# A change to a kernel

A Trainium2 kernel in raw Bass. Each change is traced through the code before it is run; then its result is given, and at the end why.

## The inputs

From the reference program:

~~~python
D_MODEL = 1024
BATCH = 1
SEQ = 1024
DEPTH = 1
DEC_BATCH = 1
DEC_SEQ = 256
PAST_LEN = 128
N_ATT_HEADS = 4
ATT_HEAD_DIM = 64
ATT_V_DIM = 2 * ATT_HEAD_DIM
ROT_DIM = ATT_HEAD_DIM // 4
ROPE_THETA = 500000.0
Q_BLOCK = 128
ATT_QK_W = N_ATT_HEADS * 2 * ATT_HEAD_DIM
ATT_V_W = N_ATT_HEADS * ATT_V_DIM
HY_WIDTH = 512
FILTER_EMB = 33
FILTER_HIDDEN = 64
DECAY_TARGET = 1e-2
FAST_DECAY_PCT = 0.3
SLOW_DECAY_PCT = 1.5
N_BRANCH = 2
IN_W = 2 * ATT_QK_W + ATT_V_W + 3 * HY_WIDTH + N_BRANCH * D_MODEL
N_MEM = 256
X_HEADS = 4
X_HEAD_DIM = D_MODEL // X_HEADS
N_EXPERTS = 16
EC_CAPACITY_FACTOR = 2
EXPERT_FF = 1024
EPS = 1e-6
kernel_name = "hybrid_diffattn_hyena_ec_encoder"
F32 = jnp.float32
~~~

The reference program's inputs, by name, type and shape:

~~~text
x_prompt: float32 [1, 1024, 1024]
x_sample: float32 [1, 256, 1024]
mem_prompt: float32 [1, 256, 1024]
mem_sample: float32 [1, 256, 1024]
norm_mix: float32 [1, 1024]
w_in: float32 [1, 1024, 5120]
lambda_q1: float32 [1, 64]
lambda_k1: float32 [1, 64]
lambda_q2: float32 [1, 64]
lambda_k2: float32 [1, 64]
subln: float32 [1, 128]
w_br_attn: float32 [1, 512, 1024]
hy_conv_w: float32 [1, 3, 1536]
hy_conv_b: float32 [1, 1536]
filt_w1: float32 [1, 33, 64]
filt_b1: float32 [1, 64]
filt_w2: float32 [1, 64, 64]
filt_b2: float32 [1, 64]
filt_w3: float32 [1, 64, 1024]
filt_freq: float32 [1, 64]
filt_bias: float32 [1, 512]
w_br_hyena: float32 [1, 512, 1024]
w_out: float32 [1, 1024, 1024]
norm_x: float32 [1, 1024]
norm_mem: float32 [1, 1024]
w_xq: float32 [1, 1024, 1024]
w_xkv: float32 [1, 1024, 2048]
w_xo: float32 [1, 1024, 1024]
norm_ffn: float32 [1, 1024]
w_router: float32 [1, 1024, 16]
w_exp_gate: float32 [1, 16, 1024, 1024]
w_exp_up: float32 [1, 16, 1024, 1024]
w_exp_down: float32 [1, 16, 1024, 1024]
norm_final: float32 [1024]
~~~

## The kernel

This version passes the check below. Parts that the changes do not touch are left out, as marked.

~~~python
from contextlib import ExitStack
import numpy as np
import concourse.bass as bass
from concourse import mybir
F32 = mybir.dt.float32
U32 = mybir.dt.uint32
BF16 = mybir.dt.bfloat16
ACT = mybir.ActivationFunctionType
ALU = mybir.AluOpType
AX = mybir.AxisListType
P = 128
D = 1024
KD = D // P
LP, LS = 1024, 256
T = LP + LS
NTP, NTS = LP // P, LS // P
NT = NTP + NTS
CHUNKS = [(0, 512), (512, 512), (1024, 256)]
# ... lines 19 to 25 left out
NMEM = 256
XH, XD = 4, 256
NE, FF = 16, 1024
CP, CS = 2 * LP // NE, 2 * LS // NE
CE = CP + CS
# ... lines 31 to 37 left out
V_MIX, V_X, V_MEM, V_FFN = 0, 8, 16, 24
V_CW, V_CB, V_FB, V_SUB, V_FREQ, V_B1, V_B2 = 32, 68, 80, 84, 85, 86, 87
NV = 88
def shape_tables():
# ... lines 42 to 82 left out
    return {
        "feat": feat, "decay": decay,
        "fwd_p": rows(tp), "fwd_s": rows(ts),
        "inv_p": rows(tp.transpose(0, 2, 1)[back] / LP), "inv_s": rows(ts.transpose(0, 2, 1)[back] / LS),
        "rope_cos": cos, "rope_sin": sin, "perm": perm, "ident": np.eye(P, dtype=f),
# ... lines 88 to 90 left out
        self.eng, self.sem, self.base, self.n = eng, sem, 0, 0
    def inc(self, ins):
        ins.then_inc(self.sem, 1)
        self.n += 1
    def value(self):
        return self.base + self.n
    def wait(self):
        self.eng.wait_ge(self.sem, self.base + self.n)
# ... lines 99 to 105 left out
mlp_mm  arg_ready sin_ready h_mm h_dve tap_abs sums_ready h_pool norm_mm invn_ready
dft_mm dft_act dft_dve x_in_0 x_in_1 x_in_2 norm_act root_rec xn_ready xn_tr ut_ready
hy_in_0 hy_in_1 hy_in_2 hy_mm raw_ready pad_zero  conv_done z_ready z_tr zt_ready
inv_mm  inv_used hz_ready wv_in v_mm v_ready lam_in  lam_sum lam_exp lam_ready
wq_in wk_in rope_in qk_mm raw_qk pm_mm  q_roped k_roped k_zero
s_mm  smax_ready exp_ready  w_ready w_tr wt_ready pv_mm o_ready
 sub_sum sub_root sub_ready sub_tr at_ready
# ... lines 113 to 119 stand in the diff
def encoder_kernel(nc, a, out_p, out_s):
    def rows_of(p, s, t, n):
        return (p if t < n else s)[(t % n) * P:(t % n + 1) * P, :]
    x_rows = [rows_of(a["x_prompt"][0], a["x_sample"][0], t, NTP) for t in range(NT)]
    out_rows = [rows_of(out_p[0], out_s[0], t, NTP) for t in range(NT)]
    mem_rows = [rows_of(a["mem_prompt"][0], a["mem_sample"][0], t, 2) for t in range(4)]
    w_in = a["w_in"][0]
    acc = nc.dram_tensor("residual_rows", [T, D], F32, kind="Internal").ap()
    hn = nc.dram_tensor("normed_rows", [T, D], F32, kind="Internal").ap()
    acc_quarters = acc.rearrange("t (j n) -> (t j) n", j=4)
    with ExitStack() as ctx:
        sem = {n: ctx.enter_context(nc.semaphore(n)) for n in SEMS}
        arena = ctx.enter_context(nc.sbuf_tensor("arena", [P, 204 * 256], F32))
        PS = ctx.enter_context(nc.psum_tensor("banks", [P, 8, 512], F32))
# ... lines 134 to 143 left out
        vec, ident, perm = small("vec", [P, NV]), small("ident_sb", [P, P]), small("perm_sb", [P, P])
# ... lines 145 to 150 left out
        rw = small("rw", [P, KD, NE])
# ... lines 152 to 164 left out
        HACC, HAB = at(186, 2, HY), at(192, 4, HY).rearrange("p (r s) c -> p r s c", r=2)
        XS = [at(182 + 4 * i, D) for i in range(3)]
        XN = [at(194 + 4 * i, D) for i in range(2)]
        SQJ = at(202, D // 2).bitcast(BF16)
        Z = at(40, HG, T)
# ... lines 170 to 175 left out
        V, AO, AT = at(80, NT, HY), at(60, NT, HY), at(100, HEADS, T)
        WV, COS, SIN = at(120, KD, HY), at(136, LP), at(140, LP)
        PP = [[at(120 + 8 * i + 4 * c, LP) for c in range(2)] for i in range(2)]
        WT = [at(144 + 4 * i, KD, P) for i in range(2)]
        WQ, WK = at(160, KD, P), at(164, KD, P)
        QKRAW, RT = [at(168, T), at(173, T)], at(178, T)
# ... lines 182 to 189 left out
        X = at(0, NT, D)
# ... lines 191 to 194 left out
        QX, KX = at(60, KD, T), at(140, KD, 2 * NMEM)
        XP, PT = [at(156 + 4 * i, XH, NMEM) for i in range(2)], [at(164 + 4 * i, 2 * XH, P) for i in range(2)]
        OT = at(100, KD, T)
        WXO = [at(40, KD, 512), at(140, KD, 512)]
        HT = at(60, KD, T)
        LG, AF = at(156, NT, NE), at(157, T)[0:NE]
        VAL, IDX = at(162, CE)[0:NE], at(163, CE)[0:NE].bitcast(U32)
        SLOT_I, SLOT_V = at(164, P + CS + P)[0:NE], at(166, P + CS + P)[0:NE]
        RM = at(168, 2, 16)
        WG, WU, WD = [at(0, KD, 512), at(32, KD, 512)], [at(16, KD, 512), at(48, KD, 512)], [at(64, KD, 512), at(80, KD, 512)]
        XE, XES = at(100, D), at(104, D)[0:CS]
        XET, HE = at(112, KD, CE), at(117, KD, CE)
# ... lines 207 to 212 left out
        def bank4(b):
            return PS[:, b, :].rearrange("p (a c) -> p a c", a=4)
        def wide(v, n):
            return v.unsqueeze(2).to_broadcast([v.shape[0], v.shape[1], n])
        def taps_at(r):
            before = 2 * r + (r > 0) + (r > NTP)
            return before + 2, before + 2 + (r in (0, NTP))
        def taps_summed(r):
            return 2 * (r + 1) - 1 - (r >= NTP)
# ... lines 222 to 224 left out
        N_X, N_MEM, N_FFN = NT, 2 * NT, 2 * NT + 4
        NORMED = N_FFN + NT
        tiles = [slice(t * P, (t + 1) * P) for t in range(NT)]
        def keys(i):
            return (0, LP) if i < NTP else (LP, LS)
        def w_blocks(i):
            return (2 * i if i < NTP else 2 * NTP + (i - NTP)), (2 if i < NTP else 1)
# ... lines 232 to 237 stand in the diff
        RAW_JOBS = [[(0, 0)], [(1, 0)], [(0, 1)], [(1, 1)], [(0, 2), (1, 2)]]
        TURN_JOBS = [[(0, 0)], [(1, 0)], [(1, 1)], [(0, 1)], [(0, 2), (1, 2)]]
        def job_bank(h, j):
            return 7 if h else j % 5
        def roped(h, j):
            done = [part for job in TURN_JOBS[:j] for part, _ in job]
            return 3 * h + done.count(0), 6 * h + 2 * done.count(1)
        block = ctx.enter_context(nc.Block())
        @block.sync
        def _(sp):
            sp.wait_ge(sem["vec_zero"], 1)
            n_vec = 0
            for row, v, r in ((V_MIX, a["norm_mix"], 8), (V_X, a["norm_x"], 8), (V_MEM, a["norm_mem"], 8),
                              (V_FFN, a["norm_ffn"], 8), (V_CB, a["hy_conv_b"], 12), (V_FB, a["filt_bias"], 4),
# ... lines 252 to 256 left out
            sp.dma_start(ident[:, :], a["ident"]).then_inc(sem["const_in"], 16)
# ... lines 258 to 265 left out
            sp.dma_start(rw[:, :, :], blocked(a["w_router"][0], 0, NE)).then_inc(sem["wr_in"], 16)
            sp.wait_ge(sem["norm_mm"], 1)
            for t in range(NT):
                if t >= 3:
                    sp.wait_ge(sem["xn_ready"], t - 2)
# ... lines 271 to 315 left out
            sp.dma_start(X[:, 0:NTP, :], a["x_prompt"][0].rearrange("(t p) d -> p t d", p=P)).then_inc(sem["xr_in"], 16)
            sp.dma_start(X[:, NTP:NT, :], a["x_sample"][0].rearrange("(t p) d -> p t d", p=P)).then_inc(sem["xr_in"], 16)
# ... lines 318 to 326 left out
            for m in (2, 3):
                sp.wait_ge(sem["xn_ready"], N_MEM + m - 1)
                sp.dma_start(MS[m % 2], mem_rows[m]).then_inc(sem[f"mem_in_{m % 2}"], 16)
            with sp.Fori(1, KD // 2) as c:
                for b in range(2):
                    sp.wait_ge(sem["xb_mm"], c * 8 + (4 * b - 4))
                    xq_load(c * 2 + b, b)
            sp.wait_ge(sem["xb_mm"], 4 * KD)
# ... lines 335 to 362 stand in the diff
            for t in range(0, NT, 2):
                sp.dma_start(at(4 * t, 2, D), acc[t * P:(t + 2) * P, :].rearrange("(t p) d -> p t d", p=P)).then_inc(sem[f"fin_in_{t // 2}"], 16)
            for t in range(NT):
                sp.wait_ge(sem["fin_ready"], t + 1)
                sp.dma_start(out_rows[t], FIN[t]).then_inc(sem["fin_out"], 16)
            sp.wait_ge(sem["fin_out"], 16 * NT)
        @block.gpsimd
        def _(pool):
            taps = Count(pool, sem["h_pool"])
            for r in range(NT):
                pool.wait_ge(sem["h_dve"], taps_at(r)[1])
                taps.inc(pool.tensor_tensor(SF[:, r, :], TAP[:, r % 2, 0, :], TAP[:, r % 2, 1, :], ALU.add))
                taps.inc(pool.tensor_tensor(DF[:, r, :], TAP[:, r % 2, 0, :], TAP[:, r % 2, 1, :], ALU.subtract))
            pool.wait_ge(sem["dft_mm"], 40)
            for n, v in enumerate(("lambda_q1", "lambda_k1", "lambda_q2", "lambda_k2")):
                pool.dma_start(LAMV[:, n, :], a[v].to_broadcast([P, DH])).then_inc(sem["lam_in"], 16)
            def gather(e, first):
                if not first:
# ... lines 381 to 384 left out
                if not first:
                    pool.wait_ge(sem["xe_tr"], e * 3)
                pool.wait_ge(sem["col_ready"], e * 2 + 2)
                pool.tensor_tensor(turn[:, :], ones[:, 0:1], ones[:, 0:1], ALU.mult)
                pool.indirect_dma_start(XE, None, hn, bass.IndirectOffsetOnAxis(ap=now_p[:, 0:1], axis=0)).then_inc(sem["gather_p"], 16)
                pool.indirect_dma_start(XES, None, hn, bass.IndirectOffsetOnAxis(ap=now_s[:, 0:1], axis=0)).then_inc(sem["gather_s"], 16)
            def scatter(e, first):
                if not first:
# ... lines 393 to 396 left out
                pool.wait_ge(sem["scol_ready"], e * 2 + 2)
                pool.wait_ge(sem["y_out"], e * 3 + 3)
                pool.tensor_tensor(turn[:, :], ones[:, 0:1], ones[:, 0:1], ALU.mult)
                pool.indirect_dma_start(acc, bass.IndirectOffsetOnAxis(ap=out_p_idx[:, 0:1], axis=0), YP, None,
                                        compute_op=ALU.add).then_inc(sem["scatter_p"], 16)
                pool.indirect_dma_start(acc_quarters, bass.IndirectOffsetOnAxis(ap=out_q_idx[:, 0:1], axis=0), YS, None,
                                        compute_op=ALU.add).then_inc(sem["scatter_s"], 16)
# ... lines 404 to 410 stand in the diff
            with pool.Fori(1, NE - 1) as e:
                gather(e + 1, False)
                scatter(e, False)
            scatter(NE - 1, False)
        @block.tensor
        def _(pe):
            def product(out, pairs):
                for n, (l, r) in enumerate(pairs):
                    last = pe.matmul(out, l, r, start=(n == 0), stop=(n == len(pairs) - 1))
                return last
            def wait(name, v):
                pe.wait_ge(sem[name], v)
            wait("vec_in", 16 * 11)
            wait("const_in", 32)
            pe.transpose(PS[:, 0, 0:NV], VROW[0:NV, :], ident[0:NV, 0:NV]).then_inc(sem["vec_tr"], 1)
            wait("feat_in", 64)
            wait("vec_ready", 1)
            for layer, (w, h) in enumerate(((W1F, FEAT), (W2F, H1))):
                if layer:
                    wait("sin_ready", 1)
                for n, (c0, cn) in enumerate(CHUNKS):
                    product(PS[:, n, 0:cn], [(w, h[:, c0:c0 + cn])]).then_inc(sem["mlp_mm"], 1)
            wait("sin_ready", 2)
            for r in range(NT):
# ... lines 435 to 437 left out
                product(PS[:, b, :], [(H2[:, tiles[r]], W3F[:, 0:HY])])
                product(PS[:, b + 1, :], [(H2[:, tiles[r]], W3F[:, HY:2 * HY])]).then_inc(sem["h_mm"], 1)
            wait("sums_ready", 1)
            for s in range(2):
                for g in range(HG):
                    last = product(PS[:, 0, 4 * s + g:4 * s + g + 1], [(HACC[:, s, tiles[g]], ones[:, 0:1])])
            last.then_inc(sem["norm_mm"], 1)
            def dft(q, even, odd):
# ... lines 446 to 449 left out
                for kind in (0, 2, 1, 3):
# ... lines 451 to 455 left out
                    product(PS[:, b + kind, :], pairs).then_inc(sem["dft_mm"], 1)
# ... lines 457 to 461 left out
            def turn_rows(q):
                wait("xn_ready", q + 1)
                for half in range(2):
                    if q >= 1:
                        wait("ut_ready", 2 * (q - 1) + half + 1)
                    for k in range(4):
                        last = pe.transpose(PS[:, 6 + half, k * P:(k + 1) * P], XN[q % 2][:, tiles[4 * half + k]], ident[:, :])
                    last.then_inc(sem["xn_tr"], 1)
# ... lines 470 to 477 left out
            def turn_z(g):
                wait("z_ready", g + 1)
                for part, (n0, n1) in enumerate(((0, 4), (4, 8), (8, 10))):
# ... lines 481 to 484 left out
                    for r in range(n0, n1):
                        base, odd = (256 * (r % 4), r // 4) if r < NTP else (LP, r - NTP)
                        last = pe.transpose(PS[:, 6 + part % 2, (r - n0) * P:(r - n0 + 1) * P],
                                            Z[:, g, base + odd:base + 256:2], ident[:, :])
                    last.then_inc(sem["z_tr"], 1)
# ... lines 490 to 504 left out
            for g in range(HG):
# ... lines 506 to 517 left out
                for odd in range(2):
                    last = product(PS[:, 5, odd * P:(odd + 1) * P],
                                   [(KS[:, 4, 2 * odd + s, tiles[g]], INVS[:, 2 * odd + s, :]) for s in range(2)])
                last.then_inc(sem["inv_mm"], 1)
            def project_job(h, j):
# ... lines 523 to 534 left out
                for n, (part, chunk) in enumerate(RAW_JOBS[j]):
                    c0, cn = CHUNKS[chunk]
                    last = product(PS[:, job_bank(h, j), n * cn:(n + 1) * cn],
                                   [((WQ, WK)[part][:, k, :], UT[:, k, c0:c0 + cn]) for k in range(KD)])
                last.then_inc(sem["qk_mm"], 1)
            def turn_job(h, j):
# ... lines 541 to 544 left out
                for n, (part, chunk) in enumerate(TURN_JOBS[j]):
                    c0, cn = CHUNKS[chunk]
                    last = product(PS[:, job_bank(h, j), n * cn:(n + 1) * cn], [(perm[:, :], QKRAW[part][:, c0:c0 + cn])])
                last.then_inc(sem["pm_mm"], 1)
            def scores(u):
# ... lines 550 to 556 left out
                for c, kk in enumerate(both):
                    if u >= 1:
                        wait("exp_ready", 2 * (u - 1) + c + 1)
                    for n in range(0, kn, 512):
                        m = min(512, kn - n)
                        last = product(PS[:, 2 * c + n // 512, 0:m], [(q[:, tiles[i]], kk[:, k0 + n:k0 + n + m])])
                    last.then_inc(sem["s_mm"], 1)
            def turn_map(u):
                before, groups = turned(u)
                wait("w_ready", u + 1)
                for g in range(groups):
                    if u >= 1:
                        wait("wt_ready", turned(u - 1)[0] + min(g + 1, turned(u - 1)[1]))
                    for m in range(4 * g, min(4 * g + 4, keys(u % NT)[1] // P)):
                        last = pe.transpose(PS[:, 4 + g, (m % 4) * P:(m % 4 + 1) * P], PP[u % 2][0][:, tiles[m]], ident[:, :])
                    last.then_inc(sem["w_tr"], 1)
            def values(u):
# ... lines 574 to 579 left out
                product(PS[:, 6, (u % 4) * P:(u % 4 + 1) * P],
                        [(WT[u % 2][:, m, :], V[:, k0 // P + m, tiles[h]]) for m in range(kn // P)]).then_inc(sem["pv_mm"], 1)
# ... lines 582 to 584 left out
            for t in range(NT):
                if t >= 2:
                    wait("v_ready", t - 1)
                product(PS[:, 6 + t % 2, :], [(UT[:, k, tiles[t]], WV[:, k, :]) for k in range(KD)]).then_inc(sem["v_mm"], 1)
# ... lines 589 to 615 left out
            for q in range(3 * HEADS):
# ... lines 617 to 619 left out
                for t in range(4 * n, min(4 * n + 4, NT)):
                    last = pe.transpose(PS[:, SUB_BANKS[q % 4], (t % 4) * P:(t % 4 + 1) * P], AO[:, t, tiles[h]], ident[:, :])
                last.then_inc(sem["sub_tr"], 1)
            wait("at_ready", 3 * HEADS)
            def merge(B, b, first):
                wait(f"mg_in_{b}", (B - b) * 32 + 64)
                wa, wh = MGW[b][2:]
                for n, (c0, cn) in enumerate(CHUNKS):
# ... lines 628 to 633 left out
                    product(PS[:, s + 3, 0:cn], [(wh[:, k, :], Z[:, k, c0:c0 + cn]) for k in range(HG)]).then_inc(sem["mg_mm"], 1)
# ... lines 635 to 642 left out
            for q in range(2 * NT):
# ... lines 644 to 646 left out
                product(PS[:, q % 6, :], [(MT[:, k, tiles[t]], WO[n][:, k, :]) for k in range(KD)]
                        ).then_inc(sem["wo_mm"], 1)
            for t in range(NT):
                turn_rows(N_X + t)
            for m in range(4):
                turn_rows(N_MEM + m)
            wait("ut_ready", 2 * N_FFN)
            wait("x1_ready", 2 * NT)
            wait("wxv_in", 16)
            for q in range(8):
# ... lines 657 to 659 left out
                product(PS[:, q % 6, :], [(MEMT[:, k, tiles[m]], WXV[:, k, n * 512:(n + 1) * 512]) for k in range(KD)]
                        ).then_inc(sem["vm_mm"], 1)
            def cross_project(B, b, first):
                wait(f"xb_in_{b}", (B - b) * 16 + 32)
                if first:
# ... lines 665 to 668 left out
                for n, (c0, cn) in enumerate(CHUNKS):
                    product(PS[:, 4 * b + n, 0:cn], [(XQW[b][:, k, :], U2T[:, k, c0:c0 + cn]) for k in range(KD)]
                            ).then_inc(sem["xb_mm"], 1)
                product(PS[:, 4 * b + 3, :], [(XKW[b][:, k, :], MEMT[:, k, :]) for k in range(KD)]).then_inc(sem["xb_mm"], 1)
            cross_project(0, 0, True)
            cross_project(1, 1, True)
            with pe.Fori(1, KD // 2) as c:
# ... lines 676 to 687 stand in the diff
                for half in range(2):
                    if i >= 1:
                        wait("pt_ready", 2 * (i - 1) + half + 1)
                    for o in range(4 * half, 4 * half + 4):
                        last = pe.transpose(PS[:, 4 + half, (o % 4) * P:(o % 4 + 1) * P],
# ... lines 693 to 699 stand in the diff
                        wait("ot_ready", 2 * (i - 1) + half + 1)
                    for o in range(4 * half, 4 * half + 4):
                        hx = o // 2
# ... lines 703 to 708 stand in the diff
            for i in range(NT):
                if i + 1 < NT:
# ... lines 711 to 740 stand in the diff
            pe.transpose(PS[:, 4, 2 * NE:3 * NE], SLOT_I[:, P + CS:2 * P + CS], ident[0:NE, 0:NE])
            pe.transpose(PS[:, 4, 3 * NE:4 * NE], SLOT_V[:, 0:P], ident[0:NE, 0:NE])
            pe.transpose(PS[:, 4, 4 * NE:5 * NE], SLOT_V[:, P + CS:2 * P + CS], ident[0:NE, 0:NE]).then_inc(sem["idx_tr"], 1)
            def turn_slots(e, first):
                wait("gather_p", e * 16 + 16)
                wait("gather_s", e * 16 + 16)
                if not first:
                    wait("xet_ready", e * 3)
                for half in range(2):
                    for k in range(4 * half, 4 * half + 4):
                        last = pe.transpose(PS[:, 3 + half, (k % 4) * P:(k % 4 + 1) * P], XE[:, tiles[k]], ident[:, :])
                    last.then_inc(sem["xe_tr"], 1)
                for k in range(KD):
                    last = pe.transpose(PS[:, 5, k * CS:(k + 1) * CS], XES[:, tiles[k]], ident[0:CS, 0:CS])
                last.then_inc(sem["xe_tr"], 1)
            def gate_up(e, first):
                wait("xet_ready", e * 3 + 3)
                for f in range(FF // P):
# ... lines 759 to 761 left out
                    if not (first and f < 3):
                        wait("he_ready", e * 8 + (f - 2))
                    for part, w in enumerate((WG, WU)):
                        last = product(PS[:, f % 3, part * CE:(part + 1) * CE],
                                       [(w[f // 4][:, k, tiles[f % 4]], XET[:, k, :]) for k in range(KD)])
                    last.then_inc(sem["gu_mm"], 1)
            def down(e, first, last_one):
                wait("he_ready", e * 8 + 8)
                if not first:
                    wait("y_out", e * 3)
                for n in range(2):
                    wait(f"ed{n}", e * 16 + 16)
                    product(PS[:, 6 + n, :], [(HE[:, f, 0:CP], WD[n][:, f, :]) for f in range(FF // P)]).then_inc(sem["dn_mm"], 1)
                if not last_one:
                    wait("xet_ready", e * 3 + 6)
                for f in range(FF // P):
                    for j in range(4):
                        last = pe.matmul(PS[CS * j:CS * (j + 1), 5, 0:256], HE[:, f, CP:CE],
                                         WD[j // 2][:, f, (j % 2) * 256:(j % 2 + 1) * 256],
                                         start=(f == 0), stop=(f == FF // P - 1), tile_position=(0, CS * j))
                last.then_inc(sem["dn_mm"], 1)
# ... lines 783 to 794 left out
        def _(act):
# ... lines 796 to 823 left out
            def raw_out(b, raw, first_bank):
                for n, off in enumerate((1, 513, LP + 3)):
                    cn = CHUNKS[n][1]
                    act.wait_ge(sem["hy_mm"], 3 * b + n + 1)
                    last = act.copy(raw[:, off:off + cn], PS[:, first_bank + n, 0:cn])
                last.then_inc(sem["raw_ready"], 1)
            def z_out(g):
                for part, (n0, n1) in enumerate(((0, 4), (4, 8), (8, 10))):
                    act.wait_ge(sem["z_tr"], 3 * g + part + 1)
                    act.copy(ZT[:, n0:n1, tiles[g]], bank4(6 + part % 2)[:, 0:n1 - n0, :]).then_inc(sem["zt_ready"], 1)
# ... lines 834 to 848 left out
            act.activation(lam[:, 2:4], lam[:, 0:2], ACT.Exp).then_inc(sem["lam_exp"], 1)
            def raw_out_job(h, j):
# ... lines 851 to 854 left out
                for n, (part, chunk) in enumerate(RAW_JOBS[j]):
                    c0, cn = CHUNKS[chunk]
                    last = act.copy(QKRAW[part][:, c0:c0 + cn], PS[:, job_bank(h, j), n * cn:(n + 1) * cn])
                last.then_inc(sem["raw_qk"], 1)
# ... lines 859 to 867 left out
            def maps(u):
                before, groups = turned(u)
                for g in range(groups):
# ... lines 871 to 874 left out
                    act.copy(WT[u % 2][:, 4 * g:4 * g + m, :], bank4(4 + g)[:, 0:m, :]).then_inc(sem["wt_ready"], 1)
# ... lines 876 to 889 left out
            def gates_out(B, b, first):
                for n, (c0, cn) in enumerate(CHUNKS):
# ... lines 892 to 895 left out
                    for part in range(2):
                        act.activation(SG[:, s, part, 0:cn], PS[:, 4 * s + part, 0:cn], ACT.Sigmoid).then_inc(sem["mg_sig"], 1)
# ... lines 898 to 902 left out
            for t in range(NT):
                act.wait_ge(sem["x1_ready"], 2 * t + 2)
                normed(N_X + t, X[:, t, :])
# ... lines 906 to 908 left out
            def queries_out(B, b):
                for n, (c0, cn) in enumerate(CHUNKS):
                    act.wait_ge(sem["xb_mm"], B * 4 + (n + 1))
                    act.copy(QX[:, bass.ds(B, 1), c0:c0 + cn].rearrange("p a n -> p (a n)"), PS[:, 4 * b + n, 0:cn]).then_inc(sem["q_ready"], 1)
# ... lines 913 to 917 left out
            def cross_exps(i):
# ... lines 919 to 921 left out
                for hx in range(XH):
                    act.activation(XP[i % 2][:, hx, :], PS[:, 2 * (i % 2) + hx // 2, (hx % 2) * NMEM:(hx % 2 + 1) * NMEM],
                                   ACT.Exp, bias=att[:, i % 2, 1, hx:hx + 1], scale=XD ** -0.5,
                                   accum_out=att[:, i % 2, 2, hx:hx + 1]).then_inc(sem["xexp_ready"], 1)
            cross_exps(0)
            for i in range(NT):
                if i + 1 < NT:
                    cross_exps(i + 1)
                for half in range(2):
                    act.wait_ge(sem["xp_tr"], 2 * i + half + 1)
                    if i >= 2:
# ... lines 933 to 942 stand in the diff
                    if not (first and f < 2):
                        act.wait_ge(sem["he_ready"], e * 8 + (f - 1))
                    act.activation(SL[:, f % 2, :], PS[:, f % 3, 0:CE], ACT.Silu).then_inc(sem["silu_ready"], 1)
            silus(0, True)
            with act.Fori(1, NE) as e:
                silus(e, False)
# ... lines 949 to 957 left out
        def _(dve):
# ... lines 959 to 965 left out
            c = step = Count(dve, sem["dve_step"])
            for layer, vb in enumerate((V_B1, V_B2)):
                if layer:
                    dve.wait_ge(sem["sin_ready"], 1)
                for n, (c0, cn) in enumerate(CHUNKS):
                    dve.wait_ge(sem["mlp_mm"], 3 * layer + n + 1)
                    c.inc(dve.tensor_scalar(ARG[:, c0:c0 + cn], PS[:, n, 0:cn], vec[:, vb:vb + 1], vec[:, V_FREQ:V_FREQ + 1],
                                            ALU.add, ALU.mult))
# ... lines 974 to 984 left out
            for r in range(NT):
# ... lines 986 to 1001 left out
                else:
                    for side in range(2):
                        step.wait()
                        step.inc(dve.tensor_tensor(into, HAB[:, r % 2, side, :], into, ALU.add))
            step.wait()
            dve.memset(lam[:, :], 0.0).then_inc(sem["sums_ready"], 1)
            dve.wait_ge(sem["norm_mm"], 1)
            dve.reciprocal(invn[:, :, :].rearrange("p a b -> p (a b)"), PS[:, 0, 0:2 * HG]).then_inc(sem["invn_ready"], 1)
# ... lines 1010 to 1028 left out
            def scaled(q, src, stored):
                dve.wait_ge(sem["norm_act"], 2 * q + 2)
                col = slice(q % 16, q % 16 + 1)
                dve.reciprocal(stat[:, 2, col], stat[:, 1, col]).then_inc(sem["root_rec"], 1)
                if q >= 2:
                    dve.wait_ge(sem["xn_tr"], 2 * (q - 1))
                if stored and q >= N_FFN + 2:
                    dve.wait_ge(sem[f"hn_out_{q % 2}"], 16 * ((q - N_FFN) // 2))
                dve.wait_ge(sem["root_rec"], q + 1)
                dve.tensor_scalar(XN[q % 2], src, stat[:, 2, col], None, ALU.mult).then_inc(sem["xn_ready"], 1)
            def rows_in(q, dst, t, gain):
                for half in range(2):
                    dve.wait_ge(sem["xn_tr"], 2 * q + half + 1)
                    g = vec[:, gain + 4 * half:gain + 4 * half + 4]
                    dve.tensor_tensor(dst[:, 4 * half:4 * half + 4, tiles[t]], bank4(6 + half), wide(g, P), ALU.mult).then_inc(sem["ut_ready"], 1)
            def norm_stage(q0, n, src, dst, gain, stored=False):
                scaled(q0, src(0), stored)
                for t in range(n):
                    if t + 1 < n:
                        scaled(q0 + t + 1, src(t + 1), stored)
                    rows_in(q0 + t, dst, t, gain)
            dve.wait_ge(sem["dft_mm"], 20)
            norm_stage(0, NT, lambda t: XS[t % 3], UT, V_MIX)
            conv, done = step, Count(dve, sem["conv_done"])
# ... lines 1053 to 1092 left out
            for g in range(HG):
# ... lines 1094 to 1097 left out
                for odd in range(2):
                    for s, bank, c0, c1, o, n in ((0, 3 + odd, 0, 512, 0, LP), (1, 5, odd * P, (odd + 1) * P, LP, LS)):
                        dst = Z[:, g, o + odd:o + n:2]
# ... lines 1101 to 1126 left out
            def rotate(h, j):
                q, k0, k1 = QK[h % 2]
                dve.wait_ge(sem["pm_mm"], 5 * h + j + 1)
                for n, (part, chunk) in enumerate(TURN_JOBS[j]):
# ... lines 1131 to 1134 left out
                    c0, cn = CHUNKS[chunk]
# ... lines 1136 to 1139 left out
                    step.wait()
                    if part == 0:
                        dve.tensor_tensor(q[:, cols], raw, RT[:, cols], ALU.add).then_inc(sem["q_roped"], 1)
                    else:
                        dve.tensor_tensor(k0[0:DH, cols], raw[0:DH, :], RT[0:DH, cols], ALU.add).then_inc(sem["k_roped"], 1)
                        dve.tensor_tensor(k1[DH:P, cols], raw[DH:P, :], RT[DH:P, cols], ALU.add).then_inc(sem["k_roped"], 1)
            def maxima(u):
                kn = keys(u % NT)[1]
                for c in range(2):
# ... lines 1149 to 1151 left out
                    step.wait()
                    dve.tensor_scalar(att[:, u % 2, 1, c:c + 1], att[:, u % 2, 0, c:c + 1], -(DH ** -0.5), None,
                                      ALU.mult).then_inc(sem["smax_ready"], 1)
            def output(u):
                h, i = u // NT, u % NT
                dve.wait_ge(sem["pv_mm"], u + 1)
                dve.tensor_scalar(AO[:, i, tiles[h]], PS[:, 6, (u % 4) * P:(u % 4 + 1) * P], att[:, u % 2, 3, 0:1], None,
                                  ALU.mult).then_inc(sem["o_ready"], 1)
            def mixed(u):
# ... lines 1161 to 1166 left out
                step.wait()
                step.inc(dve.tensor_scalar(r[:, 3, 2:3], r[:, 2, 0:1], r[:, 3, 1:2], lam[:, 0:1], ALU.mult, ALU.mult))
                step.wait()
                dve.scalar_tensor_tensor(PP[u % 2][0][:, 0:kn], PP[u % 2][1][:, 0:kn], r[:, 3, 2:3], PP[u % 2][0][:, 0:kn],
                                         ALU.mult, ALU.add).then_inc(sem["w_ready"], 1)
# ... lines 1172 to 1188 left out
            dve.tensor_reduce(sub[:, 0, :], SQ.rearrange("p t (h v) -> p (t h) v", h=HEADS), AX.X, ALU.add).then_inc(sem["sub_sum"], 1)
# ... lines 1190 to 1192 left out
            dve.tensor_tensor(heads, heads, wide(sub[:, 2, :], DV), ALU.mult).then_inc(sem["sub_ready"], 1)
            for q in range(3 * HEADS):
                h, n = q // 3, q % 3
                c0, cn = CHUNKS[n]
                dve.wait_ge(sem["sub_tr"], q + 1)
                dve.tensor_scalar(AT[:, h, c0:c0 + cn], PS[:, SUB_BANKS[q % 4], 0:cn], vec[:, V_SUB:V_SUB + 1], 1.0 - LAM_INIT,
                                  ALU.mult, ALU.mult).then_inc(sem["at_ready"], 1)
            mg = step
            def merged(B, b):
                for n, (c0, cn) in enumerate(CHUNKS):
                    s = (b + n) % 2
                    dve.wait_ge(sem["mg_sig"], B * 6 + (2 * n + 2))
                    for part in range(2):
                        mg.inc(dve.tensor_tensor(TM[:, s, part, 0:cn], SG[:, s, part, 0:cn], PS[:, 4 * s + 2 + part, 0:cn], ALU.mult))
                    mg.wait()
                    dve.tensor_tensor(MT[:, bass.ds(B, 1), c0:c0 + cn].rearrange("p a n -> p (a n)"), TM[:, s, 0, 0:cn], TM[:, s, 1, 0:cn],
                                      ALU.add).then_inc(sem["m_ready"], 1)
# ... lines 1210 to 1217 left out
            for q in range(2 * NT):
                t, n = q // 2, q % 2
                dve.wait_ge(sem["wo_mm"], q + 1)
                dst = X[:, t, n * 512:(n + 1) * 512]
                dve.tensor_tensor(dst, PS[:, q % 6, :], dst, ALU.add).then_inc(sem["x1_ready"], 1)
            norm_stage(N_X, NT, lambda t: X[:, t, :], U2T, V_X)
            norm_stage(N_MEM, 4, lambda m: MS[m % 2], MEMT, V_MEM)
# ... lines 1225 to 1228 left out
            def keys_out(B, b):
                dve.wait_ge(sem["xb_mm"], B * 4 + 4)
                dve.tensor_copy(KX[:, bass.ds(B, 1), :].rearrange("p a n -> p (a n)"), PS[:, 4 * b + 3, :]).then_inc(sem["xk_ready"], 1)
            keys_out(0, 0)
            keys_out(1, 1)
            with dve.Fori(1, KD // 2) as cc:
                for b in range(2):
                    keys_out(cc * 2 + b, b)
            xmax = xp = step
# ... lines 1238 to 1244 stand in the diff
                if i >= 1:
                    dve.wait_ge(sem["xp_ready"], i)
                s = PS[:, 2 * (i % 2):2 * (i % 2) + 2, :].rearrange("p b (h m) -> p (b h) m", h=2)
                xmax.inc(dve.tensor_reduce(r[:, 0, :], s, AX.X, ALU.max))
                xmax.wait()
                dve.tensor_scalar(r[:, 1, :], r[:, 0, :], -(XD ** -0.5), None, ALU.mult).then_inc(sem["xmax_ready"], 1)
                dve.wait_ge(sem["xexp_ready"], 4 * i + 4)
                xp.inc(dve.reciprocal(r[:, 3, :], r[:, 2, :]))
                xp.wait()
                dve.tensor_tensor(XP[i % 2], XP[i % 2], wide(r[:, 3, :], NMEM), ALU.mult).then_inc(sem["xp_ready"], 1)
                if i >= 2:
# ... lines 1256 to 1294 stand in the diff
            c.inc(dve.tensor_scalar(SLOT_I[:, CP:CE], SLOT_I[:, CP:CE], float(LP), None, ALU.add))
            c.inc(dve.tensor_copy(SLOT_V[:, 0:CP], VAL[:, 0:CP]))
            c.wait()
            for j in range(4):
                o = CE + CS * j
                c.inc(dve.tensor_scalar(SLOT_I[:, o:o + CS], SLOT_I[:, CP:CE], 4.0, float(j), ALU.mult, ALU.add))
                c.inc(dve.tensor_copy(SLOT_V[:, o:o + CS], VAL[:, CP:CE]))
            c.wait()
            dve.memset(RM[:, :, :], 0.0).then_inc(sem["slots_ready"], 1)
            dve.wait_ge(sem["idx_tr"], 1)
            dve.tensor_copy(idx_p[:, :], PS[:, 4, 0:NE]).then_inc(sem["idx_ready"], 1)
            dve.tensor_copy(idx_s[:, :], PS[0:CS, 4, NE:2 * NE]).then_inc(sem["idx_ready"], 1)
            dve.tensor_copy(idx_q[:, :], PS[:, 4, 2 * NE:3 * NE]).then_inc(sem["idx_ready"], 1)
            for s in range(2):
                dve.tensor_copy(gates[:, s, :], PS[:, 4, (3 + s) * NE:(4 + s) * NE]).then_inc(sem["idx_ready"], 1)
            dve.wait_ge(sem["idx_ready"], 5)
            def slots_in(e):
                dve.wait_ge(sem["xe_tr"], e * 3 + 3)
                for half in range(2):
                    g = vec[:, V_FFN + 4 * half:V_FFN + 4 * half + 4]
                    dve.tensor_tensor(XET[:, 4 * half:4 * half + 4, 0:CP], bank4(3 + half), wide(g, P), ALU.mult).then_inc(sem["xet_ready"], 1)
                dve.tensor_tensor(XET[:, :, CP:CE], PS[:, 5, 0:KD * CS].rearrange("p (k s) -> p k s", k=KD),
                                  wide(vec[:, V_FFN:V_FFN + KD], CS), ALU.mult).then_inc(sem["xet_ready"], 1)
            def hidden(e):
                for f in range(FF // P):
                    dve.wait_ge(sem["silu_ready"], e * 8 + (f + 1))
                    dve.tensor_tensor(HE[:, f, :], SL[:, f % 2, :], PS[:, f % 3, CE:2 * CE], ALU.mult).then_inc(sem["he_ready"], 1)
            def results(e, first):
                if not first:
                    dve.wait_ge(sem["scatter_p"], e * 16)
                    dve.wait_ge(sem["scatter_s"], e * 16)
                for n in range(2):
                    dve.wait_ge(sem["dn_mm"], e * 3 + (n + 1))
                    dve.tensor_scalar(YP[:, n * 512:(n + 1) * 512], PS[:, 6 + n, :], gates[:, 0, bass.ds(e, 1)], None,
                                      ALU.mult).then_inc(sem["y_out"], 1)
                dve.wait_ge(sem["dn_mm"], e * 3 + 3)
                dve.tensor_scalar(YS, PS[:, 5, 0:256], gates[:, 1, bass.ds(e, 1)], None, ALU.mult).then_inc(sem["y_out"], 1)
# ... lines 1332 to 1342 left out
            for t in range(NT):
                dve.wait_ge(sem["fin_act"], 2 * t + 2)
                dve.reciprocal(stat[:, 2, t:t + 1], stat[:, 1, t:t + 1]).then_inc(sem["fin_rec"], 1)
                dve.wait_ge(sem["fin_rec"], t + 1)
                dve.scalar_tensor_tensor(FIN[t], FIN[t], stat[:, 2, t:t + 1], GROW, ALU.mult, ALU.mult).then_inc(sem["fin_ready"], 1)
# ... lines 1348 to 1364 left out
~~~

## The check

Each version is built for the chip and then run in the instruction-level simulator with its race detector on. The run must end, and the outputs must be finite and agree with the reference within bounds. A version can fail by a data race, a semaphore race, a deadlock, NaN or inf, wrong values, a read of memory that it has not written, or a refusal by the build. The simulator fills memory that was never written with NaN and refuses most reads of bytes that still belong to an earlier tile. The race detector takes semaphore waits and drains, with what follows from them, as order. Queue order serves between TensorE's matmuls and transposes, except in the row-tile case below; on another engine it does not order a compute instruction's write after an earlier compute instruction's read, whatever the distance. It also counts as data races, when nothing orders them, two engines on one PSUM bank and 32-partition quadrant, reads included; two matmuls from different row tiles of one tiling mode into one bank and quadrant; and two Pool instructions in which different Q7 cores both read or both write the same 16 partitions, the cores being counted from each operand's start partition. A wait on an engine's compute instruction covers its earlier compute instructions. Most reads of SBUF or PSUM bytes last written under another tensor's name are refused, padding included.

## Change 1, to the kernel above

~~~diff
--- before.py
+++ after.py
@@ -113,7 +113,7 @@
 mg_in_0 mg_in_1 mg_mm mg_sig  m_ready wo_in xr_in wo_mm x1_ready
 mem_in_0 mem_in_1 wxv_in vm_mm vm_ready xb_in_0 xb_in_1 xb_mm q_ready xk_ready
 xs_mm  xmax_ready xexp_ready  xp_ready xp_tr pt_ready xo_mm ot_ready
-wx_in_0 wx_in_1 xo2_mm x2_ready acc_out hn_out_0 hn_out_1 wr_in rt_mm  rt_low rt_exp aff_ready aff_tr
+wx_in_0 wx_in_1 xo2_mm x2_ready acc_out acc_out_s hn_out_0 hn_out_1 wr_in rt_mm  rt_low rt_exp aff_ready aff_tr
  slots_ready idx_tr idx_ready eg0 eu0 eg1 eu1 ed0 ed1 col_ready gather_p gather_s xe_tr xet_ready
 gu_mm silu_ready he_ready scol_ready dn_mm y_out scatter_p scatter_s gain_in
 fin_act fin_rec fin_ready fin_out""".split() + [f"fin_in_{t}" for t in range(NT // 2)]
@@ -232,6 +232,12 @@
         W_HEAD = 2 * NTP + NTS
         SUB_BANKS = (2, 3, 6, 7)
         UNITS = HEADS * NT
+        XORDER = list(range(NTP, NT)) + list(range(NTP))
+        XO_JOBS = [(t, n) for n in range(2) for t in range(4)] + [(t, n) for t in range(4, NT) for n in range(2)]
+        X2_AT = [XO_JOBS.index((t, 1)) + 1 for t in range(NT)]
+        XO_PROMPT = 2 * NTP
+        def xo_bank(q):
+            return q % 4 if q < XO_PROMPT else q % 2
         def turned(u):
             before, groups = w_blocks(u % NT)
             return W_HEAD * (u // NT) + before, groups
@@ -335,28 +341,34 @@
             sp.dma_start(WXO[0], blocked(a["w_xo"][0], 0, 512)).then_inc(sem["wx_in_0"], 16)
             sp.wait_ge(sem["xs_mm"], NT)
             sp.dma_start(WXO[1], blocked(a["w_xo"][0], 512, 512)).then_inc(sem["wx_in_1"], 16)
-            for t in range(NT):
-                sp.wait_ge(sem["x2_ready"], NT + t + 1)
-                sp.dma_start(acc[tiles[t], :], X[:, t, :]).then_inc(sem["acc_out"], 16)
-                sp.wait_ge(sem["xn_ready"], N_FFN + t + 1)
-                sp.dma_start(hn[tiles[t], :], XN[t % 2]).then_inc(sem[f"hn_out_{t % 2}"], 16)
-            sp.wait_ge(sem["acc_out"], 16 * NT)
-            sp.wait_ge(sem["rt_mm"], NT)
-            def expert_load(e, first):
+            def expert_halves(e, first, which):
                 halves = (("eg0", WG[0], "w_exp_gate", 0), ("eu0", WU[0], "w_exp_up", 0),
                           ("eg1", WG[1], "w_exp_gate", 512), ("eu1", WU[1], "w_exp_up", 512),
                           ("ed0", WD[0], "w_exp_down", 0), ("ed1", WD[1], "w_exp_down", 512))
-                for n, (s, dst, w, c0) in enumerate(halves):
+                for n in which:
+                    s, dst, w, c0 = halves[n]
                     if not first and n in (0, 2):
                         sp.wait_ge(sem["gu_mm"], e * 8 + (2 * n - 4))
                     if not first and n == 4:
                         sp.wait_ge(sem["dn_mm"], e * 3)
                     src = a[w][0][bass.ds(e, 1), :, c0:c0 + 512].rearrange("e (k p) c -> p (e k) c", p=P)
                     sp.dma_start(dst, src).then_inc(sem[s], 16)
-            expert_load(0, True)
+            for t in range(NT):
+                sp.wait_ge(sem["x2_ready"], X2_AT[t])
+                s = "acc_out" if t < NTP else "acc_out_s"
+                sp.dma_start(acc[tiles[t], :], X[:, t, :]).then_inc(sem[s], 16)
+                sp.wait_ge(sem["xn_ready"], N_FFN + t + 1)
+                sp.dma_start(hn[tiles[t], :], XN[t % 2]).then_inc(sem[f"hn_out_{t % 2}"], 16)
+                if t == NTP - 1:
+                    sp.wait_ge(sem["acc_out"], 16 * NTP)
+                    expert_halves(0, True, (0, 1))
+            sp.wait_ge(sem["acc_out_s"], 16 * NTS)
+            sp.wait_ge(sem["xo2_mm"], 2 * NT)
+            sp.wait_ge(sem["rt_mm"], NT)
+            expert_halves(0, True, (2, 3, 4, 5))
             sp.dma_start(GROW, a["norm_final"].unsqueeze(0).to_broadcast([P, D])).then_inc(sem["gain_in"], 16)
             with sp.Fori(1, NE) as e:
-                expert_load(e, False)
+                expert_halves(e, False, range(6))
             sp.wait_ge(sem["gu_mm"], 8 * NE)
             sp.wait_ge(sem["scatter_p"], 16 * NE)
             sp.wait_ge(sem["scatter_s"], 16 * NE)
@@ -404,7 +416,8 @@
             pool.wait_ge(sem["idx_ready"], 5)
             pool.wait_ge(sem["hn_out_0"], 16 * NT // 2)
             pool.wait_ge(sem["hn_out_1"], 16 * NT // 2)
-            pool.wait_ge(sem["acc_out"], 16 * NT)
+            pool.wait_ge(sem["acc_out"], 16 * NTP)
+            pool.wait_ge(sem["acc_out_s"], 16 * NTS)
             gather(0, True)
             gather(1, False)
             scatter(0, True)
@@ -676,12 +689,13 @@
                 for b in range(2):
                     cross_project(c * 2 + b, b, False)
             def cross_scores(i):
-                m0 = 0 if i < NTP else NMEM
+                t = XORDER[i]
+                m0 = 0 if t < NTP else NMEM
                 if i >= 2:
                     wait("xexp_ready", 4 * (i - 1))
                 for hx in range(XH):
                     last = product(PS[:, 2 * (i % 2) + hx // 2, (hx % 2) * NMEM:(hx % 2 + 1) * NMEM],
-                                   [(QX[:, 2 * hx + j, tiles[i]], KX[:, 2 * hx + j, m0:m0 + NMEM]) for j in range(2)])
+                                   [(QX[:, 2 * hx + j, tiles[t]], KX[:, 2 * hx + j, m0:m0 + NMEM]) for j in range(2)])
                 last.then_inc(sem["xs_mm"], 1)
             def cross_turn(i):
                 wait("xp_ready", i + 1)
@@ -693,7 +707,7 @@
                                             XP[i % 2][:, o // 2, (o % 2) * P:(o % 2 + 1) * P], ident[:, :])
                     last.then_inc(sem["xp_tr"], 1)
             def cross_values(i):
-                m0 = 0 if i < NTP else 2
+                m0 = 0 if XORDER[i] < NTP else 2
                 wait("pt_ready", 2 * i + 2)
                 for half in range(2):
                     if i >= 1:
@@ -703,6 +717,13 @@
                         last = product(PS[:, 6 + half, (o % 4) * P:(o % 4 + 1) * P],
                                        [(VM[:, m0 + j, tiles[o]], PT[i % 2][:, 2 * hx + j, :]) for j in range(2)])
                     last.then_inc(sem["xo_mm"], 1)
+            def cross_project_out(q):
+                t, n = XO_JOBS[q]
+                wait(f"wx_in_{n}", 16)
+                wait("ot_ready", 2 * XORDER.index(t) + 2)
+                if q >= 4:
+                    wait("x2_ready", q - 3 if q < XO_PROMPT + 2 else q - 1)
+                product(PS[:, xo_bank(q), :], [(OT[:, k, tiles[t]], WXO[n][:, k, :]) for k in range(KD)]).then_inc(sem["xo2_mm"], 1)
             wait("q_ready", 3 * KD)
             wait("xk_ready", KD)
             cross_scores(0)
@@ -711,30 +732,40 @@
                     cross_scores(i + 1)
                 if i >= 1:
                     cross_values(i - 1)
+                if i == NT - 1:
+                    cross_project_out(0)
                 cross_turn(i)
+            cross_project_out(1)
             cross_values(NT - 1)
-            wait("ot_ready", 2 * NT)
-            for q in range(2 * NT):
-                n, t = q // NT, q % NT
-                if q % NT == 0:
-                    wait(f"wx_in_{n}", 16)
-                if q >= 6:
-                    wait("x2_ready", q - 5)
-                product(PS[:, q % 6, :], [(OT[:, k, tiles[t]], WXO[n][:, k, :]) for k in range(KD)]).then_inc(sem["xo2_mm"], 1)
             def route(t):
                 wait("ut_ready", 2 * (N_FFN + t) + 2)
-                product(PS[:, 0, t * NE:(t + 1) * NE], [(HT[:, k, tiles[t]], rw[:, k, :]) for k in range(KD)]).then_inc(sem["rt_mm"], 1)
-            wait("x2_ready", 2 * NT)
+                product(PS[:, 4, t * NE:(t + 1) * NE], [(HT[:, k, tiles[t]], rw[:, k, :]) for k in range(KD)]).then_inc(sem["rt_mm"], 1)
+            def turn_affinities(t0, n, bank):
+                for t in range(t0, t0 + n):
+                    m = t - t0
+                    last = pe.transpose(PS[0:NE, bank + m // 4, (m % 4) * P:(m % 4 + 1) * P], LG[:, t, :], ident[:, :])
+                last.then_inc(sem["aff_tr"], 1)
             wait("wr_in", 16)
-            for t in range(NT):
-                turn_rows(N_FFN + t)
-                if t >= 1:
-                    route(t - 1)
+            for q in range(2, XO_PROMPT):
+                cross_project_out(q)
+                if q in X2_AT:
+                    turn_rows(N_FFN + X2_AT.index(q))
+                if q - 1 in X2_AT:
+                    route(X2_AT.index(q - 1))
+            turn_rows(N_FFN + NTP - 1)
+            route(NTP - 1)
+            wait("aff_ready", 1)
+            turn_affinities(0, NTP, 2)
+            for q in range(XO_PROMPT, 2 * NT):
+                cross_project_out(q)
+                if q in X2_AT:
+                    turn_rows(N_FFN + X2_AT.index(q))
+                if q - 1 in X2_AT:
+                    route(X2_AT.index(q - 1))
+            turn_rows(N_FFN + NT - 1)
             route(NT - 1)
-            wait("aff_ready", 1)
-            for t in range(NT):
-                last = pe.transpose(PS[0:NE, 1 + t // 4, (t % 4) * P:(t % 4 + 1) * P], LG[:, t, :], ident[:, :])
-            last.then_inc(sem["aff_tr"], 1)
+            wait("aff_ready", 2)
+            turn_affinities(NTP, NTS, 5)
             wait("slots_ready", 1)
             pe.transpose(PS[:, 4, 0:NE], SLOT_I[:, 0:P], ident[0:NE, 0:NE])
             pe.transpose(PS[0:CS, 4, NE:2 * NE], SLOT_I[:, P:P + CS], ident[0:NE, 0:NE])
@@ -933,10 +964,13 @@
                         act.wait_ge(sem["xo_mm"], 2 * (i - 1))
                     act.copy(PT[i % 2][:, 4 * half:4 * half + 4, :], bank4(4 + half)).then_inc(sem["pt_ready"], 1)
             for t in range(NT):
-                act.wait_ge(sem["x2_ready"], NT + t + 1)
+                act.wait_ge(sem["x2_ready"], X2_AT[t])
                 normed(N_FFN + t, X[:, t, :])
-            act.wait_ge(sem["rt_low"], 1)
-            act.activation(LG, LG, ACT.Exp).then_inc(sem["rt_exp"], 1)
+                if t == NTP - 1:
+                    act.wait_ge(sem["rt_low"], 1)
+                    act.activation(LG[:, 0:NTP, :], LG[:, 0:NTP, :], ACT.Exp).then_inc(sem["rt_exp"], 1)
+            act.wait_ge(sem["rt_low"], 2)
+            act.activation(LG[:, NTP:NT, :], LG[:, NTP:NT, :], ACT.Exp).then_inc(sem["rt_exp"], 1)
             def silus(e, first):
                 for f in range(FF // P):
                     act.wait_ge(sem["gu_mm"], e * 8 + (f + 1))
@@ -1238,7 +1272,7 @@
             def cross_out(i):
                 for half in range(2):
                     dve.wait_ge(sem["xo_mm"], 2 * i + half + 1)
-                    dve.tensor_copy(OT[:, 4 * half:4 * half + 4, tiles[i]], bank4(6 + half)).then_inc(sem["ot_ready"], 1)
+                    dve.tensor_copy(OT[:, 4 * half:4 * half + 4, tiles[XORDER[i]]], bank4(6 + half)).then_inc(sem["ot_ready"], 1)
             for i in range(NT):
                 r = att[:, i % 2, :, :]
                 dve.wait_ge(sem["xs_mm"], i + 1)
@@ -1256,39 +1290,58 @@
                     cross_out(i - 2)
             cross_out(NT - 2)
             cross_out(NT - 1)
-            for q in range(2 * NT):
-                n, t = q // NT, q % NT
+            def second_residual(q):
+                t, n = XO_JOBS[q]
                 dve.wait_ge(sem["xo2_mm"], q + 1)
                 dst = X[:, t, n * 512:(n + 1) * 512]
-                dve.tensor_tensor(dst, PS[:, q % 6, :], dst, ALU.add).then_inc(sem["x2_ready"], 1)
-            norm_stage(N_FFN, NT, lambda t: X[:, t, :], HT, V_FFN, stored=True)
+                dve.tensor_tensor(dst, PS[:, xo_bank(q), :], dst, ALU.add).then_inc(sem["x2_ready"], 1)
+            def normed_tile(t):
+                scaled(N_FFN + t, X[:, t, :], True)
+                rows_in(N_FFN + t, HT, t, V_FFN)
             c = step
-            dve.wait_ge(sem["rt_mm"], NT)
-            logits = PS[:, 0, 0:NT * NE].rearrange("p (t e) -> p t e", e=NE)
-            c.inc(dve.tensor_reduce(RM[:, 0, 0:NT], logits, AX.X, ALU.max))
-            c.wait()
-            dve.tensor_tensor(LG, logits, wide(RM[:, 0, 0:NT], NE), ALU.subtract).then_inc(sem["rt_low"], 1)
-            dve.wait_ge(sem["rt_exp"], 1)
-            c.inc(dve.tensor_reduce(RM[:, 1, 0:NT], LG, AX.X, ALU.add))
-            c.wait()
-            c.inc(dve.reciprocal(RM[:, 0, 0:NT], RM[:, 1, 0:NT]))
-            c.wait()
-            dve.tensor_tensor(LG, LG, wide(RM[:, 0, 0:NT], NE), ALU.mult).then_inc(sem["aff_ready"], 1)
-            c = step
-            dve.wait_ge(sem["aff_tr"], 1)
-            for n, (c0, cn) in enumerate(CHUNKS):
-                c.inc(dve.tensor_copy(AF[:, c0:c0 + cn], PS[0:NE, 1 + n, 0:cn]))
-            c.wait()
-            for tok, rounds, s0 in ((AF[:, 0:LP], CP // 8, 0), (AF[:, LP:T], CS // 8, CP)):
-                for r in range(rounds):
-                    v = VAL[:, s0 + 8 * r:s0 + 8 * r + 8]
-                    c.inc(dve.max(v, tok))
+            def affinities(turn_no, t0, n, bank):
+                dve.wait_ge(sem["rt_mm"], t0 + n)
+                logits = PS[:, 4, t0 * NE:(t0 + n) * NE].rearrange("p (t e) -> p t e", e=NE)
+                lg = LG[:, t0:t0 + n, :]
+                c.inc(dve.tensor_reduce(RM[:, 0, t0:t0 + n], logits, AX.X, ALU.max))
+                c.wait()
+                dve.tensor_tensor(lg, logits, wide(RM[:, 0, t0:t0 + n], NE), ALU.subtract).then_inc(sem["rt_low"], 1)
+                dve.wait_ge(sem["rt_exp"], turn_no)
+                c.inc(dve.tensor_reduce(RM[:, 1, t0:t0 + n], lg, AX.X, ALU.add))
+                c.wait()
+                c.inc(dve.reciprocal(RM[:, 0, t0:t0 + n], RM[:, 1, t0:t0 + n]))
+                c.wait()
+                dve.tensor_tensor(lg, lg, wide(RM[:, 0, t0:t0 + n], NE), ALU.mult).then_inc(sem["aff_ready"], 1)
+                dve.wait_ge(sem["aff_tr"], turn_no)
+                for m in range(0, n, 4):
+                    w = P * min(4, n - m)
+                    c.inc(dve.tensor_copy(AF[:, (t0 + m) * P:(t0 + m) * P + w], PS[0:NE, bank + m // 4, 0:w]))
+            def largest(tok, s0, r, rounds):
+                c.wait()
+                v = VAL[:, s0 + 8 * r:s0 + 8 * r + 8]
+                c.inc(dve.max(v, tok))
+                c.wait()
+                c.inc(dve.max_index(IDX[:, s0 + 8 * r:s0 + 8 * r + 8], v, tok))
+                if r + 1 < rounds:
                     c.wait()
-                    c.inc(dve.max_index(IDX[:, s0 + 8 * r:s0 + 8 * r + 8], v, tok))
-                    if r + 1 < rounds:
-                        c.wait()
-                        c.inc(dve.match_replace(tok, v, tok, -1.0))
-                        c.wait()
+                    c.inc(dve.match_replace(tok, v, tok, -1.0))
+            for q in range(XO_PROMPT):
+                second_residual(q)
+                if q + 1 in X2_AT:
+                    normed_tile(X2_AT.index(q + 1))
+            affinities(1, 0, NTP, 2)
+            between = {2: lambda: second_residual(XO_PROMPT), 5: lambda: second_residual(XO_PROMPT + 1),
+                       6: lambda: scaled(N_FFN + NTP, X[:, NTP, :], True), 8: lambda: second_residual(XO_PROMPT + 2),
+                       9: lambda: rows_in(N_FFN + NTP, HT, NTP, V_FFN), 10: lambda: second_residual(XO_PROMPT + 3),
+                       11: lambda: scaled(N_FFN + NTP + 1, X[:, NTP + 1, :], True),
+                       12: lambda: rows_in(N_FFN + NTP + 1, HT, NTP + 1, V_FFN)}
+            for r in range(CP // 8):
+                largest(AF[:, 0:LP], 0, r, CP // 8)
+                if r in between:
+                    between[r]()
+            affinities(2, NTP, NTS, 5)
+            for r in range(CS // 8):
+                largest(AF[:, LP:T], CP, r, CS // 8)
             c.wait()
             c.inc(dve.tensor_copy(SLOT_I[:, 0:CE], IDX))
             c.wait()
~~~

### Trace

1. Hunks in diff order.
 - SEMS: adds `acc_out_s`.
 - Constants: `XORDER`, `XO_JOBS`, `X2_AT`, `XO_PROMPT`, `xo_bank`.
 - Sync: `expert_load` becomes `expert_halves` with a `which` list. Halves 0 and 1 (WG[0], WU[0], arena 0-32) load after tile 7 is stored; the rest load after `acc_out_s`, `xo2_mm`, `rt_mm`.
 - Pool: waits `acc_out` 128 and `acc_out_s` 32.
 - PE cross attention: query tiles are taken in `XORDER`; `cross_project_out` uses banks 0-3.
 - PE tail: projection, `turn_rows` (banks 6, 7), `route` (now bank 4) and `turn_affinities` (banks 2, 3, then 5) are interleaved.
 - ACT: `X2_AT` waits; the exponential is split in two.
 - DVE: `cross_out` reordered; `second_residual`, `normed_tile`, `affinities`, `largest`, and the `between` table.

2. Tables by hand. NTP=8, NTS=2, NT=10, so `XORDER` = 8, 9, 0..7. `XO_JOBS`: q0-3 are (0..3, 0), q4-7 are (0..3, 1), then (4,0),(4,1) at q8, q9, up to (7,0),(7,1) at q14, q15, (8,·) at q16, q17, (9,·) at q18, q19. `X2_AT` = [5, 6, 7, 8, 10, 12, 14, 16, 18, 20]. `XO_PROMPT` = 16.

3. Is a projection bank reused too early? q4 (bank 0) waits `x2_ready` 1, so q0 has been read. q15 (bank 3) waits 12, covering q11. q16 (bank 0) waits 13, covering q12; q17 waits 14, covering q13. q18 waits 17 (q16) and q19 waits 18 (q17). Each value covers the previous tenant.

4. Can q0 write bank 0 while scores of i=8 are still read there? `cross_turn(8)` ran earlier on PE and waited `xp_ready` 9. That DVE write follows the maximum over banks 0-1 and `xexp_ready` 36, so both readers are done. Banks 1-3 (q1, q2, q3) come after `cross_turn(9)` with `xp_ready` 10. Closed for all four.

5. Operands of q0: `ot_ready` 2*2+2 = 6 is `cross_out(2)`, which writes tile `XORDER[2]` = 0. That matches. q16 waits 2, which is tile 8. `wx_in_1` is needed from q4, and its load waits `xs_mm` 10, already reached by then. No cycle appears.

6. Early loads. WG[0] and WU[0] cover X tiles 0-7 (4 KiB each). Sync has waited `xn_ready` N_FFN+8 and `acc_out` 128. The first follows DVE's `scaled`, which waited `norm_act`; the second means that the stores landed. With its own semaphore for the sample rows, 128 cannot be filled by other increments.

7. First PE tail loop, q=2..15. q=5: `turn_rows(24)`. q=6: `turn_rows(25)`, then `route(0)`. q=7: tile 2 and `route(1)`. q=8: tile 3 and `route(2)`. q=9: `route(3)`. q=10: tile 4. q=14: tile 6. q=15: `route(6)`. Then the explicit `turn_rows(N_FFN + NTP - 1)` and `route(NTP - 1)` handle tile 7. DVE runs `normed_tile(t)` after `second_residual(X2_AT[t]-1)`, so its order matches. With N_FFN = 2*10+4 = 24, `xn_tr` stands at 64 after q index 31, and `rt_mm` at 8.

8. Banks 6, 7 at the first `turn_rows(24)`: `xn_ready` 25 comes from DVE after `cross_out(9)`, so the old reads are covered. Bank 4 at `route(0)`: `cross_values(9)` waited `pt_ready` 20, so the ACT copies are done.

9. First affinity turn: `rt_mm` 8, `rt_low` 1, ACT's exponential after its tile 7, `aff_ready` 1, then transposes into banks 2 and 3, whose residual reads (q14, q15) precede `aff_ready`. DVE copies 512 columns from each bank. `LG`, `RM` and `AF` overlie XP and PT, but `xo2_mm` 16 puts DVE after PE's last reads of those. Sound up to here.

10. Second PE loop, q=16..19, with the test `if q in X2_AT:`. Is 16 in `X2_AT`? Yes, at index 7. So q=16 issues `turn_rows(N_FFN + 7)` again, although the line before the affinity wait already issued it. Its waits (`xn_ready` 32, `ut_ready` 61 and 62) are long met. It transposes XN[1] into banks 6 and 7 a second time and raises `xn_tr` to 66. At q=17, `if q - 1 in X2_AT` issues `route(7)` again: `rt_mm` 9. At q=18 `turn_rows(32)` raises `xn_tr` to 68; q=19 runs `route(8)`, `rt_mm` 10; then `turn_rows(33)` gives 70 and `route(9)` gives 11.

11. Who relies on these counts? `rows_in(32, ...)` waits `xn_tr` 2*32+half+1 = 65 and 66. The duplicate of tile 7 alone meets both. The transposes of tile 8 end at 67 and 68. So does anything else order DVE's read of `bank4(6)` after `turn_rows(32)`? In `between`, DVE does `scaled` for 32 at r=6, `second_residual(18)` at r=8 (waits `xo2_mm` 19) and `rows_in` at r=9. PE issues `cross_project_out(18)`, which gives `xo2_mm` 19, before `turn_rows(32)`; a wait on that product covers only earlier PE work. The `ut_ready` 63 and 64 waits inside `turn_rows(32)` come from tile 7. Nothing orders PE's writes of banks 6 and 7 against DVE's reads of them.

12. The same shift elsewhere. `affinities(2, ...)` waits `rt_mm` 10, now reached by `route(8)`, while `route(9)` writes bank 4 unordered with DVE's reduction. `rows_in(33)` waits 67 and 68, met by `turn_rows(32)`. Sync's `rt_mm` 10 lets WD loads over HT (60-100) start before `route(9)` has read it. All are missing orders of the same kind.

13. Could the surplus stop the run or be a semaphore race instead? Extra increments only release waits earlier. `turn_rows(33)` needs `ut_ready` 65, which `rows_in(32)` provides, so there is no cycle. `xn_tr` and `rt_mm` are raised only by PE, in order, so the same increments meet each wait. Depending on timing, tile 8 could also get the rows of tile 7.

14. Weighing. The unordered pair on banks 6 and 7 exists on every schedule, because the wait value is met by an earlier increment whatever the timing. PSUM is guarded by bank and quadrant in the Trainium skill, and the check counts unordered accesses. Wrong values are only a possible consequence. The forecast is a data race, first at `rows_in` of sample tile 8 against `turn_rows(32)`.

Verdict before the run: it fails with a data race (chance of passing: 3 in 100).

### Result

The version failed with a data race.

~~~text
PsumBankConflict: PSUM bank conflict (core 0): DVE READ(banks) and the earlier PE WRITE(banks) both use PSUM bank 6, partitions 0-31, and nothing orders them: the earlier instruction is PE instruction #3479 and engine DVE is only synchronized with PE instructions through #3475.
Prior Instruction I-4354 :  PE Matmult out=[dt.float32@banks_set+3456:[[4096, 128], [1, 128]]] in=[dt.float32@ident_sb_set:[[128, 128], [1, 128]], dt.float32@arena_set+50048:[[52224, 128], [1, 128]]] start_tensor_calc=True stop_tensor_calc=True is_transpose=True tile_size=(128, 128) tile_position=(0, 0)  update:S[xn_tr]++1
Current Instruction I-8650 : DVE TensorTensor wait:S[xn_tr]>=65 out=[dt.float32@arena_set+16384:[[52224, 128], [1280, 4], [1, 128]]] in=[dt.float32@banks_set+3072:[[4096, 128], [1, 512]], dt.float32@vec_set+24:[[88, 128], [1, 4], [0, 128]]] op=AluOpType.mult  update:S[ut_ready]++1
~~~

## Trying a fix

Step 10 found it: `if q in X2_AT:` in the second PE loop repeats tile 7. So the `S[xn_tr]>=65` of DVE I-8650, `rows_in` for tile 8, is met by the repeat, while PE #3479 (`banks_set+3456`, bank 6) transposes tile 8. The repeated `route(7)` shifts `rt_mm` likewise. Both tests must look at sample tiles only.

~~~diff
--- before.py
+++ after.py
@@ -759,7 +759,7 @@
             for q in range(XO_PROMPT, 2 * NT):
                 cross_project_out(q)
-                if q in X2_AT:
+                if q in X2_AT[NTP:]:
                     turn_rows(N_FFN + X2_AT.index(q))
-                if q - 1 in X2_AT:
+                if q - 1 in X2_AT[NTP:]:
                     route(X2_AT.index(q - 1))
             turn_rows(N_FFN + NT - 1)
~~~

`X2_AT[NTP:]` is [18, 20], so the loop issues only `turn_rows(32)` at q=18 and `route(8)` at q=19; tile 9 follows. `xn_tr` then ends at 68 and `rt_mm` at 10, and the waits of `rows_in`, `affinities(2, ...)` and Sync name the right work. `route(8)` waits `ut_ready` 66, given before DVE needs `route(9)`, so no cycle appears. The remaining risk is a hidden order fault in the left-out lines or in the `between` interleaving. Chance of passing: 89 in 100.

The patched version passed the check.

The run bears out the patch as a cure: tile 7 is turned and routed once, and both counts name the right tiles again. It adds no wait and gives up neither an overlap nor a part of the change. The first tail loop needs no such slice, since it stops at q = 15. The `rt_mm` half never failed by itself, so no run proves it alone, and the patched version was not run on a chip.

## Why change 1 failed

The rule comes from the code: a wait on a cumulative count names one turn only if its value counts every increment before that turn, and the values here count each turn once. The earlier kernel did that through a single loop over the tiles, with one peeled `route(NT - 1)`.

A chip could be harmed too, where the two accesses meet in time. The wait can pass early, and the PSUM page of the Trainium skill says that TensorE writing and VectorE reading one bank and quadrant at the same time raises `PSUM_COLLISION`, with mostly wrong read data.

The trace in hindsight. The forecast was right, by the real cause. Steps 10 and 11 decide the case and hold: the message confirms the pair, bank 6 and the missing order.

Step 12's further faults were not run alone, but the arithmetic holds, and the patched version has none of them: `route(9)` is its tenth increment of `rt_mm`, and 67 and 68 come from `turn_rows(33)`. Step 13's remark that the surplus neither stops the run nor is a semaphore race fits the result. Step 13's other remark, that tile 8 could take tile 7's rows, was not shown by a run.

To carry over. When a loop that raises a cumulative semaphore is split and its last item is peeled off, list every trip at the seam and check that each item is issued as often as the wait values assume, here once. An increment that those values leave out lets later waits on that count pass early.
